# A change to a kernel

A Trainium2 kernel in raw Bass. Each change is traced through the code before it is run; then its result is given, and at the end why.

## The inputs

From the reference program:

~~~python
D_MODEL = 1024
BATCH = 1
SEQ = 256
DEPTH = 1
GLA_HEADS = 4
GLA_DK = 64
GLA_DV = 128
GLA_GATE_RANK = 16
GLA_GATE_TEMP = 16.0
GLA_CHUNK = 64
SWA_HEADS = 8
SWA_KV_HEADS = 2
SWA_HEAD_DIM = 64
SWA_WINDOW = 128
SWA_BLOCK = 128
PEER_HEADS = 8
PEER_N_KEYS = 128
PEER_N_EXPERTS = PEER_N_KEYS * PEER_N_KEYS
PEER_QUERY_DIM = 256
PEER_TOPK = 16
PEER_TOKEN_BLOCK = 128
RMS_EPS = 1e-6
GLA_QK_WIDTH = GLA_HEADS * GLA_DK
GLA_WIDTH = GLA_HEADS * GLA_DV
SWA_WIDTH = SWA_HEADS * SWA_HEAD_DIM
SWA_KV_WIDTH = SWA_KV_HEADS * SWA_HEAD_DIM
MIX_WIDTH = GLA_WIDTH + SWA_WIDTH
IN_WIDTH = 2 * GLA_QK_WIDTH + GLA_WIDTH + GLA_GATE_RANK + GLA_WIDTH + SWA_WIDTH + 2 * SWA_KV_WIDTH
DEPTH_2 = 2
N_HEADS = 8
HEAD_DIM = D_MODEL // N_HEADS
Q_LORA = 256
KV_LORA = 128
IDX_HEADS = 8
IDX_DIM = 64
IDX_TOPK_MAX = 256
N_KV_GROUPS = 2
HEADS_PER_GROUP = N_HEADS // N_KV_GROUPS
CMP_LEN = 32
CMP_STRIDE = 16
CMP_HID = 256
SLC_BLK = 64
N_SLC_MAX = 16
WIN = 512
D_FF = 4 * D_MODEL
Q_BLK = 128
def setup_inputs(seed=0):
    out = dict(first_inputs(seed))
    for name, value in second_inputs(seed + 1).items():
        if name != "x":
            out[name + "_2"] = value
    return out
def setup_inputs(seed=0):
    import zlib
    import numpy as np
    out = dict(_drawn_inputs(seed))
    spreads = {}
    factors = {'norm2_g': 3.291,
     'b_gla_alpha': 2.944,
     'gla_norm_g': 3.818,
     'swa_norm_g': 3.269,
     'g_attn_2': 2.708,
     'g_mlp_2': 15.709,
     'a_g_q_lat_2': 3.11,
     'a_g_kv_lat_2': 8.0,
     'a_g_k_idx_2': 3.164,
     'g_kv_shared_2': 200.0,
     'cmp_pos_k_2': 28.37,
     'g_final_2': 175.449,
     'cmp_pos_v_2': 64.0}
    for name, (base, spread) in spreads.items():
        noise = np.random.default_rng([zlib.crc32(name.encode()), seed]).standard_normal(out[name].shape)
        drawn = base * np.exp(spread * noise) if base else spread * noise
        out[name] = __import__('jax').numpy.asarray(drawn.astype(out[name].dtype))
    for name, factor in factors.items():
        out[name] = (out[name] * factor).astype(out[name].dtype)
    return out
~~~

## The kernel

This version passes the check below. Parts that the changes do not touch are left out, as marked.

~~~python
from contextlib import ExitStack
import concourse.bass as bass
from concourse import mybir
ALU = mybir.AluOpType
ACT = mybir.ActivationFunctionType
F32 = mybir.dt.float32
BF16 = mybir.dt.bfloat16
F32R = mybir.dt.float32r
U32 = mybir.dt.uint32
I32 = mybir.dt.int32
AX = mybir.AxisListType.X
P = 128
# ... lines 13 to 26 left out
NH, HD = 8, 128
# ... lines 28 to 34 left out
_COUNTS = [("w_in", 18), ("w_out", 8), ("peer_q", 16), ("peer_u", 128),
           ("peer_v", 128), ("a_in", 4), ("q_idx", 1), ("uq", 2), ("uk", 1), ("uv", 1), ("a_o", 8), ("mlp0", 64),
           ("kv", 8), ("w2", 1), ("kv_t", 4), ("w1k", 8), ("w1v", 8), ("b_in", 8), ("b_o", 8), ("mlp1", 64)]
# ... lines 38 to 46 left out
_USES = [("w_in", 18), ("w_out", 8), ("peer_q", 16), ("peer_u", 128), ("a_in", 4), ("q_idx", 2), ("a_o", 8),
         ("mlp0", 32), ("kv", 12), ("b_in", 8), ("b_o", 8), ("mlp1", 32)]
# ... lines 49 to 53 left out
for _name, _k in _COUNTS:
    if _name in ("w_out", "peer_q", "peer_u", "peer_v", "a_o", "mlp0", "kv", "w1k", "w1v", "b_in", "b_o", "mlp1"):
# ... lines 56 to 63 left out
XSPLIT = {n: i for i, n in enumerate(["w_out", "a_o", "b_in", "b_o"])}
# ... lines 65 to 78 left out
def attention_units():
    units = [("swa", tt, j + 4 * half, 0, True, True) for tt in range(TT) for j in range(4) for half in range(2)]
    units += [("dsa", tt, h, 0, True, True) for tt in range(TT) for h in range(NH)]
# ... lines 82 to 84 left out
UNITS = attention_units()
SPAN = {k: (min(i for i, u in enumerate(UNITS) if u[0] == k), 1 + max(i for i, u in enumerate(UNITS) if u[0] == k))
        for k in ("swa", "dsa", "nsa")}
OUTNO, _outs = [], {}
for _u in UNITS:
# ... lines 90 to 101 left out
def build(nc, xT_d, c_d, cols_d, ada_d, weights_d, small_d, alpha_d, keys_d, relb_d, onehot_d, sinks_d, fin_row_d, out_d):
    ctx = ExitStack()
    with ctx:
# ... lines 105 to 142 left out
        def area(part, *dims):
# ... lines 144 to 151 left out
            elif len(dims) == 3:
                v = v.rearrange("p (a b c) -> p a b c", b=dims[1], c=dims[2])
            elif len(dims) == 4:
# ... lines 155 to 210 left out
        qT, oT = area("back", NH, T), area("back", NH, T)
# ... lines 212 to 279 left out
        def turned_psum(u):
            at0 = (1024, 1536)[u % 2] if UNITS[u][0] == "nsa" else (512, 1536)[u % 2]
# ... lines 282 to 289 left out
        def keys_of(u):
            return P if UNITS[u][1] == 0 else T
        def tick(g, per_round, base):
            return base if g is None else g * per_round + base
        halves = (slice(0, 512), slice(512, D))
        def split_high(act, name, k, g=None):
            n = SLOT[name] + k
            act.wait_ge(slot_full[n % RING], tick(g, BODY // RING * 16, 16 * (n // RING + 1)))
            act.wait_ge(s["slots_used"], tick(g, BODY, n - 1))
            for half in halves:
                nc.scalar.activation(ring_hi[:, n % 2, half], ring[:, n % RING, half], ACT.Copy).then_inc(s["split_hi"], 1)
        def split_low(eng, api, name, k, g=None):
            n = SLOT[name] + k
            for j, half in enumerate(halves):
                eng.wait_ge(s["split_hi"], tick(g, 2 * BODY, 2 * (SPLIT[name] + k) + j + 1))
                api.tensor_tensor(ring_lo[:, n % RING, half], ring[:, n % RING, half],
                                  ring_hi[:, n % 2, half], ALU.subtract).then_inc(s[LOW[name][0]], 1)
# ... lines 307 to 329 left out
        def _(pool):
# ... lines 331 to 374 left out
            for i in range(2 * PH):
                split_low(pool, nc.gpsimd, "peer_q", i)
            with pool.Fori(0, NKEY // BODY) as g:
                for k in range(BODY):
                    split_low(pool, nc.gpsimd, "peer_u", k, g)
# ... lines 380 to 420 left out
            u0, u1 = SPAN["dsa"]
            for u in range(u0, u1):
                tt, h = UNITS[u][1:3]
# ... lines 424 to 434 left out
            for u in range(*SPAN["nsa"]):
                _, tt, h, b = UNITS[u][:4]
# ... lines 437 to 444 left out
        def _(pe):
# ... lines 446 to 480 left out
            def up_slot(name, k, e, g, per_round, x=None, xs=(Xh, Xl)):
                n = SLOT[name] + k
                pe.wait_ge(s["evacs"], tick(g, per_round, e - 1))
                for c in range(C):
# ... lines 485 to 488 left out
                    last = three(entry(e), n, slice(c * P, (c + 1) * P), xs[0][:, c, :], xs[1][:, c, :], c == 0, c == C - 1)
                last.then_inc(s["slots_used"], 1)
            def raw_slot(name, between):
                n, (xh, xl) = SLOT[name], raw_x[name]
                pe.wait_ge(s["evacs"], USE[name] - 1)
                for c in range(C):
# ... lines 495 to 497 left out
                    last = three(entry(USE[name]), n, slice(c * P, (c + 1) * P), xh[:, c, :], xl[:, c, :], c == 0, c == C - 1)
# ... lines 499 to 508 left out
            def down_slot(name, k, xh, xl, g):
                n = SLOT[name] + k
                for m in range(C):
                    if m % 4 == 0:
                        split_ready(name, k, m // 4, g)
                    last = three(pacc[:, m, :], n, slice(m * P, (m + 1) * P), xh, xl, False, False)
                last.then_inc(s["slots_used"], 1)
            def token_slot(name, k, xh, xl, g):
                n = SLOT[name] + k
                for half, w in enumerate(halves):
                    split_ready(name, k, half, g)
                    for tt in range(TT):
                        out = paccf[:, tt * D + half * 512:tt * D + (half + 1) * 512]
                        rows = slice(tt * P, (tt + 1) * P)
# ... lines 523 to 534 left out
            def attend(kind, query, keys, values, extra=None, between=None):
                u0, u1 = SPAN[kind]
# ... lines 537 to 556 left out
                def products(u):
                    pe.wait_ge(s["att_copied"], u + 1)
                    w = OUTNO[u]
                    if kind != "nsa" or (UNITS[u][5] and (w - NSA_OUT) % 8 >= 2):
                        if w >= 2:
                            pe.wait_ge(s["att_out"], w - 1)
                    elif UNITS[u][4] and (w - NSA_OUT) % 8 < 2:
# ... lines 564 to 568 left out
                    if extra and UNITS[u][5]:
                        pairs = [extra(u)] + pairs
                    for k, (v, p) in enumerate(pairs):
                        last = mm(out, v, p, start=(kind != "nsa" and k == 0 and UNITS[u][4]),
                                  stop=(k == len(pairs) - 1 and UNITS[u][5]), skip_group_check=(kind == "nsa"))
                    last.then_inc(s["att_pv"], 1)
                for step in range(u0, u1 + 4):
                    if between:
                        between(step - u0)
                    if step < u1:
                        scores(step)
                    if u0 <= step - 3 < u1:
                        transposes(step - 3)
                    if u0 <= step - 4 < u1:
# ... lines 583 to 608 left out
            def keys_at(h):
                return slice((h % 2) * 64, (h % 2) * 64 + 64)
            for h in range(GH):
                for c in range(NCHUNK):
                    for i in range(NSUB):
                        rows = slice((c % 2) * 64, (c % 2) * 64 + 64)
# ... lines 615 to 626 left out
            for c in range(3):
                for h in range(GH):
                    rows = slice((c % 2) * 64, (c % 2) * 64 + 64)
# ... lines 630 to 634 left out
            for h in range(GH):
                for c in range(NCHUNK):
                    rows = slice((c % 2) * 64, (c % 2) * 64 + 64)
# ... lines 638 to 653 left out
            def half_rows(u):
                return slice((u % 2) * 64, (u % 2) * 64 + 64)
            def swa_query(u):
                tt, h = UNITS[u][1:3]
# ... lines 658 to 663 left out
            attend("swa", swa_query, swa_keys, swa_values)
# ... lines 665 to 672 left out
            def first_query():
                n, e = SLOT["peer_q"], USE["peer_q"]
                pe.wait_ge(s["evacs"], e - 1)
                for c in range(C):
# ... lines 677 to 679 left out
                    last = three(entry(e), n, slice(c * P, (c + 1) * P), Xh[:, c, :], Xl[:, c, :], c == 0, c == C - 1)
# ... lines 681 to 781 left out
            for i in range(TT * IH):
                tt, h = i // IH, i % IH
                rows = slice((h % 2) * 64, (h % 2) * 64 + 64)
# ... lines 785 to 810 left out
            attend("dsa", lambda u: qa[:, UNITS[u][2], UNITS[u][1] * P:(UNITS[u][1] + 1) * P],
                   lambda u: ckv[:, 0:keys_of(u)], lambda u: (slice(0, P), [ckvT[:, k, :] for k in range(TT)]))
            pe.wait_ge(s["att_out"], OUTNO[SPAN["dsa"][1] - 1] + 1)
            n = SLOT["uv"]
            wait_slot(n)
            for h in range(NH):
                last = mm(pacc[:, h, :], slot(n)[:, h * P:(h + 1) * P], oT[:, h, :], start=True, stop=True)
            last.then_inc(s["slots_used"], 1)
            for i in range(C):
                up_slot("a_o", i, USE["a_o"] + i, None, 0, "a_o" if i == 0 else None)
# ... lines 821 to 834 left out
            def last_rows(name, k):
                n = SLOT[name] + k
                for tt in range(TT):
                    rows = slice(tt * P, (tt + 1) * P)
# ... lines 839 to 846 left out
            def mlp(name):
# ... lines 848 to 853 left out
                if name == "mlp1":
                    residual_rows("b_o")
# ... lines 856 to 886 left out
            for kv in range(2):
# ... lines 888 to 890 left out
                for i in range(8):
                    n = SLOT[name] + i
                    for l in range(4):
                        if l % 2 == 0:
                            split_ready(name, i, l // 2, None)
                        xh, xl, w = xk_h[:, kv, 4 * i + l, :], xk_l[:, kv, 4 * i + l, :], slice(l * HID, (l + 1) * HID)
# ... lines 897 to 924 left out
            for i in range(C):
# ... lines 926 to 928 left out
                elif i == 1:
                    compressed()
                elif i == 3:
# ... lines 932 to 934 left out
                elif i > 3:
                    cmp_scores(i - 1)
            pe.wait_ge(s["vc_ready"], 1)
            def nsa_keys(u):
                _, tt, h, b = UNITS[u][:4]
                return KV[:, (4, 8)[b] + h // 4, 0:keys_of(u)]
            def nsa_values(u):
                _, tt, h, b = UNITS[u][:4]
                return slice(0, P), [KV[:, (6, 10)[b] + h // 4, k * P:(k + 1) * P] for k in range(TT)]
            def nsa_between(i):
                if i == 1:
                    cmp_scores(NH - 1)
                elif i == 4:
                    pe.wait_ge(s["cmp_shifted"], 1)
                elif i == 7:
# ... lines 950 to 955 left out
                elif i == 12:
                    pe.wait_ge(s["cmp_t_copied"], 1)
            attend("nsa", lambda u: qT[:, UNITS[u][2], UNITS[u][1] * P:(UNITS[u][1] + 1) * P], nsa_keys, nsa_values,
                   lambda u: (vcz[:, UNITS[u][2], :], pcT[:, UNITS[u][1], :]), nsa_between)
            pe.wait_ge(s["att_out"], OUTNO[SPAN["nsa"][1] - 1] + 1)
            for i in range(C):
                up_slot("b_o", i, USE["b_o"] + i, None, 0, "b_o" if i == 0 else None)
            mlp("mlp1")
        @block.scalar
        def _(act):
# ... lines 966 to 973 left out
                f(dst, src, ACT.Square).then_inc(s["squares"], 1)
            def root(k, width=D):
                act.wait_ge(s["sums"], k)
                f(R[:, 0:T], pn[:, 0:T], ACT.Sqrt, scale=1.0 / width, bias=eps[:, 0:1]).then_inc(s["roots"], 1)
            def raw_high(name, c):
                col, at0 = raw_gain[name]
                f(raw_x[name][0][:, c, :], XT[:, c, :], ACT.Copy, scale=column(col, at0 + c)).then_inc(s["raw_hi"], 1)
            def raw_square(name, c):
                f(sq[:, c, :], XT[:, c, :], ACT.Square).then_inc(s["raw_sq"], 1)
            def x_high(x, j):
                f(Xh[:, 4 * j:4 * j + 4, :], x, ACT.Copy).then_inc(s["x_hi"], 1)
            def both_high(x):
                for j in range(2):
                    x_high(x[:, 4 * j:4 * j + 4, :], j)
            def evac(n_slot, dst, src, **k):
                act.wait_ge(s["slots_used"], n_slot + 1)
                f(dst, src, k.pop("func", ACT.Copy), **k).then_inc(s["evacs"], 1)
            def attend(kind, out_of, between=None):
                u0, u1 = SPAN[kind]
                Sx, Px, PTx = (Ssw, Psw, PTsw) if kind == "swa" else (Sb, Pb, PTb)
                def exps(u):
                    wid = keys_of(u) + (1 if kind == "swa" else 0)
                    act.wait_ge(s["att_max"], u + 1)
                    if u >= 4:
                        act.wait_ge(s["att_transposed"], u - 3)
                    f(Px[:, u % 4, 0:wid], Sx[:, u % 4, 0:wid], ACT.Exp, bias=stats[:, u % 4:u % 4 + 1],
                      accum_out=stats[:, 4 + u % 4:5 + u % 4]).then_inc(s["att_exp"], 1)
                def copies(u):
                    act.wait_ge(s["att_transposed"], u + 1)
                    if kind == "nsa" and u == u0 + 4:
                        act.wait_ge(s["cmp_t"], 1)
                        f(pcT, paccf[:, 1280:1536].rearrange("p (a b) -> p a b", a=TT), ACT.Copy).then_inc(s["cmp_t_copied"], 1)
                    if u >= 2:
                        act.wait_ge(s["att_pv"], u - 1)
                    f(PTx[:, u % 2, 0:keys_of(u)], turned_psum(u)[:, 0:keys_of(u)],
                      ACT.Copy).then_inc(s["att_copied"], 1)
                def outs(u):
                    if UNITS[u][5]:
                        rows, dst = out_of(u)
                        w = OUTNO[u]
                        act.wait_ge(s["att_pv"], u + 1)
# ... lines 1015 to 1026 stand in the diff
            act.dma_start(XT[:, :, :], xT_d).then_inc(s["x_loaded"], 16)
            act.wait_ge(s["casts_made"], 1)
            act.wait_ge(s["c_loaded"], 16)
            f(cs, cs, ACT.Silu).then_inc(s["c_silu"], 1)
            act.wait_ge(s["x_loaded"], 16)
            squares(XT[:, :, :], sq[:, :, :])
            root(NORM["n1"])
            for h in range(NH):
                act.wait_ge(s["row_psum"], h + 1)
                f(brow[:, h, :], row_bank(h)[:, 0:BROW], ACT.Copy).then_inc(s["row_copied"], 1)
            act.wait_ge(s["xn_ready"], 1)
            for c in range(C):
                act.wait_ge(s["h_scaled"], c + 1)
                f(HTf[:, c, :], HTf[:, c, :], ACT.Identity, bias=mod[:, 2 * c + 1:2 * c + 2],
                  scale=mod[:, 2 * c:2 * c + 1]).then_inc(s["h_chunks"], 1)
            act.wait_ge(s["alr_psum"], 1)
            f(alr[0:16, :], pm[0:16, 0:T], ACT.Copy).then_inc(s["alr_copied"], 1)
            act.wait_ge(s["z_psum"], 1)
            for hp in range(HP):
                last = f(zb[:, hp, :], pn[:, hp * T:(hp + 1) * T], ACT.Identity, bias=column("b_alpha", hp))
            step(last)
            act.wait_ge(s["row_copied"], NH)
            act.dma_start(row_dram.rearrange("h p n -> p h n"), brow).then_inc(s["row_stored"], 16)
            step(f(zab, zb, ACT.Abs))
            step(f(zab, zab, ACT.Exp, scale=-1.0))
            f(zln, zab, ACT.Ln, bias=ones[:, 0:1]).then_inc(s["la_parts"], 1)
            for i in range(18):
                e = USE["w_in"] + i
                src = entry(e)
                n_slot = SLOT["w_in"] + i
                if i < 2:
                    evac(n_slot, qg[:, i, :], src, scale=float(GK) ** -0.5)
                elif i < 4:
                    evac(n_slot, kg[:, i - 2, :], src)
                elif i < 8:
                    evac(n_slot, rs[:, i - 4, :], src, func=ACT.Silu)
                elif i < 12:
                    evac(n_slot, qs[:, i - 8, :], src, scale=float(SD) ** -0.5)
                elif i == 12:
                    evac(n_slot, ks, src)
                elif i < 17:
                    evac(n_slot, vg[:, :, i - 13, :], src.rearrange("p (a b) -> p a b", a=TT))
# ... lines 1069 to 1090 left out
            def swa_out(u):
                r = slice((u % 2) * 64, (u % 2) * 64 + 64)
                return r, os_[r, UNITS[u][2] % 4, UNITS[u][1] * P:(UNITS[u][1] + 1) * P]
            act.wait_ge(s["gla_done"], 1)
            x_high(og, 0)
            split_high(act, "w_out", 0)
            split_high(act, "w_out", 1)
            attend("swa", swa_out)
# ... lines 1099 to 1103 left out
            for i in range(2, C):
                split_high(act, "w_out", i)
                act.wait_ge(s["evacs"], USE["w_out"] + i - 1)
                f(sq[:, i - 2, :], XT[:, i - 2, :], ACT.Square).then_inc(s["h2_sq"], 1)
            split_high(act, "peer_q", 0)
            act.wait_ge(s["evacs"], USE["w_out"] + C - 1)
            f(sq[:, C - 2, :], XT[:, C - 2, :], ACT.Square).then_inc(s["h2_sq"], 1)
            split_high(act, "peer_q", 1)
# ... lines 1112 to 1123 left out
            for i in range(2 * PH):
                if i + 2 < 2 * PH:
                    split_high(act, "peer_q", i + 2)
# ... lines 1127 to 1145 left out
            split_high(act, "peer_u", 0)
            split_high(act, "peer_u", 1)
            with act.Fori(0, GATED_FROM // BODY) as g:
                for k in range(BODY):
                    split_high(act, "peer_u", k + 2, g)
# ... lines 1151 to 1159 left out
            with act.Fori(GATED_FROM // BODY, (GATED_FROM + GROUPS) // BODY) as g:
                for k in range(BODY):
                    split_high(act, "peer_u", k + 2, g)
                    gated_tile(k, slab_psum(k), g)
            act.wait_ge(s["combined"], GROUPS + 2)
            for k in range(GATED_FROM + GROUPS, NKEY):
                if k + 2 < NKEY:
                    split_high(act, "peer_u", k + 2)
                else:
                    value_slice(k + 2 - NKEY)
                    split_high(act, "peer_v", k + 2 - NKEY)
                gated_tile(k, slab_psum(k))
            act.wait_ge(s["weighted"], NKEY - GATED_FROM + 2)
            with act.Fori(0, NKEY // BODY - 1) as g:
                for k in range(BODY):
                    split_high(act, "peer_v", k + 2, g)
                    value_slice(k + 2, g)
            for k in range(NKEY - BODY, NKEY - 2):
                split_high(act, "peer_v", k + 2)
                value_slice(k + 2)
            act.wait_ge(s["acc_done"], 1)
            f(scr[:, 0:D], paccf[:, 0:D], ACT.Copy).then_inc(s["acc_copied"], 1)
            for c in range(C):
                act.wait_ge(s["fin_x"], c + 1)
                f(sq[:, c, :], XT[:, c, :], ACT.Square).then_inc(s["fin_sq"], 1)
            act.wait_ge(s["sums"], NORM["attn0"])
            f(r_own, pu[:, 0, 0:T], ACT.Sqrt, scale=1.0 / D, bias=eps[:, 0:1]).then_inc(s["roots"], 1)
            def latent_square(i):
                act.wait_ge(s["slots_used"], SLOT["a_in"] + i + 1)
                f(sq[:, i, :], latent(i), ACT.Square).then_inc(s["lat_sq"], 1)
            act.wait_ge(s["normed"], NORM["fin"])
            f(r_both, r_both, ACT.Sqrt, scale=1.0 / D, bias=eps[:, 0:1]).then_inc(s["roots"], 1)
            for i in range(4):
                latent_square(i)
            act.wait_ge(s["lat_scaled"], 1)
            f(lat[:, T:3 * T], lat[:, T:3 * T], ACT.Sqrt, scale=1.0 / P, bias=eps[:, 0:1])
            f(lat[:, 0:T], lat[:, 0:T], ACT.Sqrt, scale=1.0 / QL, bias=eps[:, 0:1]).then_inc(s["roots"], 1)
            act.wait_ge(s["widx_psum"], 1)
            f(wi, pm[:, 0:TT * IH].rearrange("p (a b) -> p a b", a=TT), ACT.Copy,
              scale=float(IH) ** -0.5 * float(IDIM) ** -0.5).then_inc(s["widx_copied"], 1)
            for i in range(TT * IH):
                tt = i // IH
                act.wait_ge(s["rel_psum"], i + 1)
                if i >= 4:
                    act.wait_ge(s["rel_added"], i - 3)
                f(rel[:, i % 4, 0:(tt + 1) * P], score_psum(i)[:, 0:(tt + 1) * P], ACT.Relu).then_inc(s["rel_relu"], 1)
            for i in range(2):
                act.wait_ge(s["slots_used"], SLOT["uq"] + i + 1)
                last = f(qT[:, 4 * i:4 * i + 4, :], pacc[:, 4 * i:4 * i + 4, :], ACT.Copy)
            last.then_inc(s["q_copied"], 1)
            act.wait_ge(s["ckv_psum"], 1)
# ... lines 1211 to 1221 stand in the diff
                    raw_high(name, i)
                    raw_square(name, i)
                    if i + 2 < C:
                        split_high(act, product, i + 2)
                    else:
                        split_high(act, name, i + 2 - C)
            def mlp(name, x_no, tiles):
                root(NORM[name])
                def hidden_tile(k, g=None):
                    j, done = k % 4, (k // BODY) * 4 + k % 4
                    act.wait_ge(s["evacs"], tick(g, 4, USE[name] + done + 1))
                    f(act_t[:, j, :], relu_t[:, j, :], ACT.Square)
                    f(act_h[:, j, :], relu_t[:, j, :], ACT.Square).then_inc(s["act_hi"], 1)
                with act.Fori(0, FF // P // 4 - 1) as g:
                    for k in range(BODY):
                        split_high(act, name, k + 2, g)
                        if k < 4:
                            hidden_tile(k, g)
                for k in range(2 * FF // P - BODY, 2 * FF // P):
                    if k + 2 < 2 * FF // P:
                        split_high(act, name, k + 2)
                    if k % BODY < 4:
                        hidden_tile(k)
            after_product("a_o", "mlp0")
            mlp("mlp0", 4, 0)
            split_high(act, "kv", 0)
            for c in range(C):
                act.wait_ge(s["x_chunks"], c + 1)
                raw_high("kv", c)
                raw_square("kv", c)
            split_high(act, "kv", 1)
            root(NORM["attn1"])
            for i in range(2, 8):
                split_high(act, "kv", i)
            for kv in range(2):
                act.wait_ge(s["windows_ready"], 2 * kv + 2)
                f(xk_h[:, kv, :, :], xk[:, kv, :, :], ACT.Copy).then_inc(s["xk_hi"], 1)
            act.wait_ge(s["slots_used"], SLOT["kv"] + 8)
            act.wait_ge(s["normed"], NORM["attn1"])
            both_high(HTb)
            split_high(act, "w1k", 0)
            split_high(act, "w1k", 1)
            act.wait_ge(s["gate_psum"], 1)
            f(gates, paccf[:, 1536:1536 + TT * 24].rearrange("p (a b) -> p a b", a=TT), ACT.Exp, scale=-1.0)\
                .then_inc(s["gate_exp"], 1)
            def hidden(kv):
                act.wait_ge(s["slots_used"], SLOT[("w1k", "w1v")[kv]] + 8)
                f(hgelu[0:2 * NCMP, kv, :], (pm, pn)[kv][0:2 * NCMP, 0:HID], ACT.Gelu_apprx_tanh).then_inc(s["hid_gelu"], 1)
            for i in range(2, 8):
                split_high(act, "w1k", i)
            split_high(act, "w1v", 0)
            split_high(act, "w1v", 1)
            hidden(0)
            for i in range(2, 8):
                split_high(act, "w1v", i)
            split_high(act, "b_in", 0)
            split_high(act, "b_in", 1)
            hidden(1)
            for i in range(C):
                if i + 2 < C:
                    split_high(act, "b_in", i + 2)
                evac(SLOT["b_in"] + i, qT[:, i, :], entry(USE["b_in"] + i), scale=float(HD) ** -0.5)
                if i == 0:
                    act.wait_ge(s["hid_psum"], 1)
                    f(hid.rearrange("p a b c -> p (a b) c"),
                      paccf[:, 1024:1024 + P].rearrange("p (a c) -> p a c", c=32)[:, :, 0:2 * NCMP], ACT.Copy)\
                        .then_inc(s["hid_copied"], 1)
                elif i == 1:
                    act.wait_ge(s["w2_psum"], 1)
# ... lines 1291 to 1299 stand in the diff
                elif i == 21:
                    act.wait_ge(s["att_out"], NSA_OUT + NH)
                    x_high(oT[:, 0:4, :], 0)
            attend("nsa", lambda u: (slice(0, P), oT[:, UNITS[u][2], UNITS[u][1] * P:(UNITS[u][1] + 1) * P]), nsa_between)
            act.wait_ge(s["att_out"], OUTNO[SPAN["nsa"][1] - 1] + 1)
            x_high(oT[:, 4:8, :], 1)
            after_product("b_o", "mlp1")
            mlp("mlp1", 6, 32)
            act.wait_ge(s["roots"], NORM["mlp1"])
            for tt in range(TT):
                act.wait_ge(s["rows_done"], tt + 1)
                f(scratch[:, tt, :], paccf[:, tt * D:(tt + 1) * D], ACT.Square,
                  accum_out=stats[:, tt:tt + 1]).then_inc(s["row_squares"], 1)
                act.wait_ge(s["row_squares"], tt + 1)
                f(stats[:, 4 + tt:5 + tt], stats[:, tt:tt + 1], ACT.Sqrt, scale=1.0 / D, bias=eps[:, 0:1])\
                    .then_inc(s["row_roots"], 1)
        @block.vector
        def _(dve):
            v = nc.vector
            n = [0]
            def step(ins):
                n[0] += 1
                ins.then_inc(s["chain_dve"], 1)
                dve.wait_ge(s["chain_dve"], n[0])
            def x_low(name, x, j):
                dve.wait_ge(s["x_hi"], 2 * XSPLIT[name] + j + 1)
                v.tensor_tensor(Xl[:, 4 * j:4 * j + 4, :], x, Xh[:, 4 * j:4 * j + 4, :], ALU.subtract)\
                    .then_inc(s["x_split"], 1)
            def both_low(name, x):
                for j in range(2):
                    x_low(name, x[:, 4 * j:4 * j + 4, :], j)
            def scaled(dst, src, gains, k, width=T):
                dve.wait_ge(s["roots"], k)
                step(v.reciprocal(R[:, 0:T], R[:, 0:T]))
                for c in range(len(gains)):
                    last = v.scalar_tensor_tensor(dst[:, c, :], src[:, c, :], gains[c], R[:, 0:T], ALU.mult, ALU.mult)
                return last
            def attend(kind, bias, filler=None):
                u0, u1 = SPAN[kind]
                Sx, Px = (Ssw, Psw) if kind == "swa" else (Sb, Pb)
                def logits(u):
                    L = keys_of(u)
                    dve.wait_ge(s["att_scored"], u + 1)
                    if u >= 4:
                        dve.wait_ge(s["att_exp"], u - 3)
                    bias(u, Sx[:, u % 4, 0:L], score_psum(u)[:, 0:L])
                    dve.wait_ge(s["att_biased"], u + 1)
                    wid = L + (1 if kind == "swa" else 0)
                    v.reduce_max(stats[:, u % 4:u % 4 + 1], Sx[:, u % 4, 0:wid], AX, negate=True)\
                        .then_inc(s["att_max"], 1)
                def normed(u):
                    dve.wait_ge(s["att_exp"], u + 1)
                    inverse = v.reciprocal(stats[:, 8 + u % 4:9 + u % 4], stats[:, 4 + u % 4:5 + u % 4])
                    if kind == "nsa":
                        inverse.then_inc(s["att_inverse"], 1)
                        return
                    step(inverse)
                    pr = Px[:, u % 4, 0:keys_of(u)]
                    v.tensor_scalar(pr, pr, stats[:, 8 + u % 4:9 + u % 4], None, ALU.mult).then_inc(s["att_normed"], 1)
                for st in range(u0, u1 + 1):
                    if st < u1:
                        logits(st)
                    if u0 <= st - 1:
                        normed(st - 1)
                    if filler is not None:
                        filler(st - u0)
# ... lines 1366 to 1466 left out
            def swa_bias(u, S, ps):
                tt, h = UNITS[u][1:3]
# ... lines 1469 to 1473 left out
            split_low(dve, v, "w_out", 0)
            split_low(dve, v, "w_out", 1)
            attend("swa", swa_bias, filler=lambda i: modulation(5 * C + i // 2, 1) if i % 2 and i < 2 * C else None)
# ... lines 1477 to 1488 left out
            def raw_residual(product, name):
                for i in range(C):
# ... lines 1491 to 1495 left out
                    if i + 2 < C:
                        split_low(dve, v, product, i + 2)
                    elif i + 2 == C:
                        split_low(dve, v, name, 0)
                raw_low(name, C - 1)
                split_low(dve, v, name, 1)
# ... lines 1502 to 1506 left out
            def residual(name, gate=None):
                for i in range(C):
                    if i + 2 < C:
                        split_low(dve, v, name, i + 2)
# ... lines 1511 to 1526 left out
            for i in range(C):
                if i + 2 < C:
                    split_low(dve, v, "w_out", i + 2)
# ... lines 1530 to 1653 left out
            for k in range(GATED_FROM + GROUPS, NKEY):
                if k + 2 >= NKEY:
                    slice_low(k + 2 - NKEY)
                    split_low(dve, v, "peer_v", k + 2 - NKEY)
                weigh(k, slab_psum(k))
            dve.wait_ge(s["weighted"], NKEY - GATED_FROM + 2)
            with dve.Fori(0, NKEY // BODY - 1) as g:
                for k in range(BODY):
                    split_low(dve, v, "peer_v", k + 2, g)
# ... lines 1663 to 1667 left out
            for k in range(NKEY - BODY, NKEY - 2):
                split_low(dve, v, "peer_v", k + 2)
# ... lines 1670 to 1711 left out
            dve.wait_ge(s["roots"], NORM["lat"])
            step(v.reciprocal(lat[:, 2 * T:3 * T], lat[:, 2 * T:3 * T]))
            v.tensor_tensor(ki, ki, lat[:, 2 * T:3 * T], ALU.mult)
            step(v.reciprocal(lat[:, 0:T], lat[:, 0:T]))
            dve.wait_ge(s["slots_used"], SLOT["q_idx"] + 1)
            for j in range(2):
                v.tensor_tensor(qi[:, 2 * j:2 * j + 2, :], pu[:, (USE["q_idx"] + j) % 2, :].rearrange("p (a b) -> p a b", a=2),
                                strided(lat[:, 0:1], [[0, 2], [1, T]]), ALU.mult).then_inc(s["evacs"], 1)
            v.tensor_tensor(cq, cq, strided(lat[:, 0:1], [[0, 2], [1, T]]), ALU.mult).then_inc(s["q_in"], 1)
            step(v.reciprocal(lat[:, T:2 * T], lat[:, T:2 * T]))
            v.tensor_tensor(ckv, ckv, lat[:, T:2 * T], ALU.mult).then_inc(s["ckv_in"], 1)
            dve.wait_ge(s["widx_copied"], 1)
            for i in range(TT * IH):
                tt, h = i // IH, i % IH
                L = (tt + 1) * P
                dve.wait_ge(s["rel_relu"], i + 1)
                if i % IH:
                    dve.wait_ge(s["rel_added"], i)
                    v.scalar_tensor_tensor(score[:, tt, 0:L], rel[:, i % 4, 0:L], wi[:, tt, h:h + 1], score[:, tt, 0:L],
                                           ALU.mult, ALU.add).then_inc(s["rel_added"], 1)
                else:
                    v.tensor_scalar(score[:, tt, 0:L], rel[:, i % 4, 0:L], wi[:, tt, h:h + 1], None, ALU.mult)\
                        .then_inc(s["rel_added"], 1)
            dve.wait_ge(s["causal_done"], TT)
            for r in range(ITOP // 8):
                for tt in range(TT):
                    L = (tt + 1) * P
                    src = score if r == 0 else work
                    last = v.max(top8[:, tt, :], src[:, tt, 0:L])
                step(last)
                for tt in range(TT):
                    L = (tt + 1) * P
                    src = score if r == 0 else work
                    last = v.match_replace(work[:, tt, 0:L], top8[:, tt, :], src[:, tt, 0:L], -3.0e38)
                step(last)
            dve.wait_ge(s["x_ready"], 2)
            for tt in range(TT):
                L = (tt + 1) * P
                v.tensor_scalar(selb[:, tt, 0:L], work[:, tt, 0:L], -2.0e38, NEG, ALU.is_gt, ALU.mult)\
                    .then_inc(s["chosen"], 1)
            def dsa_bias(u, S, ps):
                tt, h = UNITS[u][1:3]
# ... lines 1754 to 1765 stand in the diff
                v.tensor_copy(stats[:, 0:1], stats[:, 0:1]).then_inc(s["normed"], 1)
                def relu(k, g=None):
                    j, done = k % 4, (k // BODY) * 4 + k % 4
                    dve.wait_ge(s["slots_used"], tick(g, BODY, SLOT[name] + k + 1))
                    v.scalar_tensor_tensor(relu_t[:, j, :], entry(USE[name] + j), 0.0, R[:, 0:T], ALU.max, ALU.mult)\
                        .then_inc(s["evacs"], 1)
                def hidden_low(k, g=None):
                    done = (k // BODY) * 4 + k % 4 + (0 if name == "mlp0" else FF // P)
                    dve.wait_ge(s["act_hi"], tick(g, 4, done + 1))
                    v.tensor_tensor(act_l[:, k % 4, :], act_t[:, k % 4, :], act_h[:, k % 4, :], ALU.subtract)\
                        .then_inc(s["act_tiles"], 1)
                n_slots = 2 * FF // P
                with dve.Fori(0, n_slots // BODY - 1) as g:
                    for j in range(BODY):
                        split_low(dve, v, name, j + 2, g)
                        if j < 4:
                            relu(j, g)
                        if 1 <= j < 5:
                            hidden_low(j - 1, g)
                for j in range(n_slots - BODY, n_slots):
                    if j + 2 < n_slots:
                        split_low(dve, v, name, j + 2)
                    if j % BODY < 4:
                        relu(j)
                    if 1 <= j % BODY < 5:
                        hidden_low(j - 1)
            mlp_out("mlp0", 2)
            split_low(dve, v, "kv", 0)
            dve.wait_ge(s["acc_done"], 2)
            for c in range(C):
                v.tensor_tensor(XT[:, c, :], pacc[:, c, :], XT[:, c, :], ALU.add).then_inc(s["x_chunks"], 1)
                if c:
                    raw_low("kv", c - 1)
            raw_low("kv", C - 1)
            split_low(dve, v, "kv", 1)
            inverse_root(NORM["attn1"])
            def window(i):
                kv, g = i // 2, i % 2
                dve.wait_ge(s["evacs"], USE["kv"] + 4)
                src = strided(KV[:, i, 0:1], [[1, CL], [CS, NCMP]])
                ps = strided(column(("pos_k", "pos_v")[kv]), [[1, CL], [0, NCMP]])
                v.tensor_tensor(xk[:, kv, :, g * NCMP:(g + 1) * NCMP], src, ps, ALU.add).then_inc(s["windows_ready"], 1)
# ... lines 1808 to 1813 left out
            for i in range(8):
                if i + 2 < 8:
                    split_low(dve, v, "kv", i + 2)
# ... lines 1817 to 1832 left out
            split_low(dve, v, "w1k", 0)
            split_low(dve, v, "w1k", 1)
            kv_out(11)
            split_low(dve, v, "w1k", 2)
# ... lines 1837 to 1839 left out
            split_low(dve, v, "w1k", 3)
# ... lines 1841 to 1844 left out
            for i in range(4, 8):
                split_low(dve, v, "w1k", i)
            for i in range(8):
                split_low(dve, v, "w1v", i)
            for i in range(C):
                split_low(dve, v, "b_in", i)
                if i == 2:
                    dve.wait_ge(s["hid_copied"], 1)
                    for j in range(2):
                        for g in range(2):
                            src = strided(hid[:, 1, j, g * NCMP:g * NCMP + 1], [[0, 4], [1, NCMP]])
                            last = v.tensor_copy(hx[:, j, 4 * g:4 * g + 4, 0:NCMP], src)
                    last.then_inc(s["hid_spread"], 1)
                elif i == 3:
                    dve.wait_ge(s["w2_psum"], 1)
                    for h in range(NH):
                        last = v.tensor_scalar(vcz[:, h, :], paccf[:, 512:512 + P], blk[:, h:h + 1], None, ALU.mult)
                    last.then_inc(s["vc_ready"], 1)
            v.memset(cP[:, :, NCMP:16], 0.0)
            def on_blocks(t, k=NCMP):
                return strided(t[:, 0, 0:1], [[16, TT], [0, NH], [1, k]])
            def cmp_shift():
                lg = paccf[:, 0:TT * NH * 16].rearrange("p (a b c) -> p a b c", a=TT, b=NH)[:, :, :, 0:NCMP]
                cS4 = cS.rearrange("p (a b) c -> p a b c", a=TT)
                dve.wait_ge(s["cmp_psum"], 1)
                step(v.tensor_tensor(cS4[:, :, :, 0:NCMP], lg, on_blocks(cbias), ALU.add))
                step(v.reduce_max(cst[:, 0, :], cS[:, :, 0:NCMP], AX))
                v.tensor_tensor(cS[:, :, 0:NCMP], cS[:, :, 0:NCMP], strided(cst[:, 0, 0:1], [[1, TT * NH], [0, NCMP]]),
                                ALU.subtract).then_inc(s["cmp_shifted"], 1)
            def cmp_weights():
                dve.wait_ge(s["cmp_exp"], 1)
                cP4 = cP.rearrange("p (a b) c -> p a b c", a=TT)
                step(v.tensor_tensor(cP4[:, :, :, 0:NCMP], cP4[:, :, :, 0:NCMP], on_blocks(cmask), ALU.mult))
                step(v.tensor_reduce(cst[:, 1, :], cP[:, :, 0:NCMP], AX, ALU.add))
                step(v.tensor_scalar(cst[:, 1, :], cst[:, 1, :], 1e-30, None, ALU.max))
                step(v.reciprocal(cst[:, 2, :], cst[:, 1, :]))
                g0 = strided(gates[:, 0, 0:1], [[3, TT * NH]])
                step(v.tensor_tensor(cst[:, 3, :], cst[:, 2, :], g0, ALU.mult))
                v.tensor_tensor(cP[:, :, 0:NCMP], cP[:, :, 0:NCMP], strided(cst[:, 3, 0:1], [[1, TT * NH], [0, NCMP]]), ALU.mult)\
                    .then_inc(s["cmp_ready"], 1)
            def nsa_bias(u, S, ps):
                L = keys_of(u)
                v.tensor_tensor(S, ps, Bt[:, UNITS[u][2], T - L:T], ALU.add).then_inc(s["att_biased"], 1)
            def nsa_filler(i):
                if i == 0:
# ... lines 1890 to 1899 stand in the diff
            mlp_out("mlp1", 3)
            def rows_out(tt):
                dve.wait_ge(s["row_roots"], tt + 1)
                step(v.reciprocal(stats[:, 8 + tt:9 + tt], stats[:, 4 + tt:5 + tt]))
                for half in halves:
                    v.scalar_tensor_tensor(out_rows[:, tt, half], paccf[:, tt * D + half.start:tt * D + half.stop],
                                           stats[:, 8 + tt:9 + tt], fin_row[:, half], ALU.mult, ALU.mult)\
                        .then_inc(s["out_ready"], 1)
            dve.wait_ge(s["weights_row_loaded"], 16)
            rows_out(0)
            rows_out(1)
def kernel(**inputs):
    import numpy as np
    import concourse.bacc as bacc
    from concourse.bass_utils import run_bass_kernel_spmd
    a = {k: np.asarray(v) for k, v in inputs.items()}
    def tiles(w):
        return w.reshape(C, P, -1, P).transpose(2, 1, 0, 3).reshape(-1, P, D)
    w_in = a["w_in"][0]
    cut = np.cumsum([256, 256, 512, 16, 512, 512, 128, 128])
    qg, kg, vg, alr, rg, qs, ks, vs = np.split(w_in, cut[:-1], axis=1)
    pair = np.array([[j, j + 4] for j in range(4)]).ravel()
    qs = qs.reshape(D, SH, SD)[:, pair].reshape(D, -1)
    w_out = a["w_out"][0]
    w_out = np.concatenate([w_out[:512], w_out[512:].reshape(SH, SD, D)[pair].reshape(512, D)])
    swa_g = a["swa_norm_g"][0].reshape(SH, SD)[pair].reshape(-1)
    u = a["peer_u"][0].reshape(NKEY, NKEY, C, P).transpose(1, 3, 2, 0).reshape(NKEY, P, D)
    v = a["peer_v"][0].reshape(NKEY, NKEY, D).transpose(1, 0, 2)
    a_in = a["a_w_in_2"][0]
    kidx = a_in[:, 384:448]
    a_tiles = tiles(np.concatenate([a_in[:, :384], kidx, kidx], axis=1))
    def rows2(w):
        return w.reshape(2, P, -1, 512).transpose(2, 1, 0, 3).reshape(-1, P, D)
    def mlp(l):
        up = tiles(a["w_up_2"][l]).reshape(-1, 4, P, D)
        down = a["w_down_2"][l].reshape(-1, 4, P, D)
        return np.concatenate([up, down], axis=1).reshape(-1, P, D)
    def w1(w):
        return w.reshape(8, 4, P, HID).transpose(0, 2, 1, 3).reshape(8, P, D)
    w2 = np.concatenate([w.reshape(2, P, P).transpose(1, 0, 2).reshape(P, 256)
                         for w in (a["cmp_w2_k_2"], a["cmp_w2_v_2"])] + [np.zeros((P, 512), np.float32)], axis=1)[None]
# ... lines 1941 to 1980 left out
~~~

## The check

Each version is built for the chip and then run in the instruction-level simulator with its race detector on. The run must end, and the outputs must be finite and agree with the reference within bounds. A version can fail by a data race, a semaphore race, a deadlock, NaN or inf, wrong values, a read of memory that it has not written, or a refusal by the build. The simulator fills memory that was never written with NaN and refuses most reads of bytes that still belong to an earlier tile. The race detector takes semaphore waits and drains, with what follows from them, as order. Queue order serves between TensorE's matmuls and transposes, except in the row-tile case below; on another engine it does not order a compute instruction's write after an earlier compute instruction's read, whatever the distance. It also counts as data races, when nothing orders them, two engines on one PSUM bank and 32-partition quadrant, reads included; two matmuls from different row tiles of one tiling mode into one bank and quadrant; and two Pool instructions in which different Q7 cores both read or both write the same 16 partitions, the cores being counted from each operand's start partition. A wait on an engine's compute instruction covers its earlier compute instructions. Most reads of SBUF or PSUM bytes last written under another tensor's name are refused, padding included.

## Change 1, to the kernel above

~~~diff
--- before.py
+++ after.py
@@ -1015,12 +1015,12 @@
                         f(dst, out_psum(w, rows), ACT.Copy)\
                             .then_inc(s["att_out"], 1)
                 for st in range(u0, u1 + 5):
-                    if st < u1:
-                        exps(st)
                     if u0 <= st - 3 < u1:
                         copies(st - 3)
                     if u0 <= st - 5 < u1:
                         outs(st - 5)
+                    if st < u1:
+                        exps(st)
                     if between:
                         between(st - u0)
             act.dma_start(cs, c_d.partition_broadcast(P)).then_inc(s["c_loaded"], 16)
@@ -1211,11 +1211,12 @@
             f(ckvT, pn[:, 0:T].rearrange("p (a b) -> p a b", a=TT), ACT.Copy).then_inc(s["ckv_copied"], 1)
             act.wait_ge(s["slots_used"], SLOT["uk"] + 1)
             f(qa, pacc[:, :, :], ACT.Copy, scale=float(HD) ** -0.5).then_inc(s["qabs_copied"], 1)
-            split_high(act, "a_o", 0)
-            attend("dsa", lambda u: (slice(0, P), oT[:, UNITS[u][2], UNITS[u][1] * P:(UNITS[u][1] + 1) * P]))
+            def dsa_between(i):
+                if i == 10 or i == 12:
+                    split_high(act, "a_o", i // 2 - 5)
+            attend("dsa", lambda u: (slice(0, P), oT[:, UNITS[u][2], UNITS[u][1] * P:(UNITS[u][1] + 1) * P]), dsa_between)
             act.wait_ge(s["slots_used"], SLOT["uv"] + 1)
             both_high(pacc)
-            split_high(act, "a_o", 1)
             def after_product(product, name):
                 for i in range(C):
                     act.wait_ge(s["evacs"], USE[product] + i + 1)
@@ -1291,9 +1292,9 @@
                     f(kc, paccf[:, 0:2 * NCMP], ACT.Copy).then_inc(s["kc_copied"], 1)
                 elif i == 2:
                     f(spare[:, 0:1], eps[:, 0:1], ACT.Exp)
-            split_high(act, "b_o", 0)
-            split_high(act, "b_o", 1)
             def nsa_between(i):
+                if i == 10 or i == 12:
+                    split_high(act, "b_o", i // 2 - 5)
                 if i == 1:
                     act.wait_ge(s["cmp_shifted"], 1)
                     f(cP, cS, ACT.Exp).then_inc(s["cmp_exp"], 1)
@@ -1754,12 +1755,13 @@
                 L = keys_of(u)
                 dve.wait_ge(s["att_prebias"], u - SPAN["dsa"][0] + 1)
                 v.tensor_tensor(S, ps, S, ALU.add).then_inc(s["att_biased"], 1)
-            split_low(dve, v, "a_o", 0)
-            attend("dsa", dsa_bias)
+            def dsa_filler(i):
+                if i == 12 or i == 14:
+                    split_low(dve, v, "a_o", i // 2 - 6)
+            attend("dsa", dsa_bias, filler=dsa_filler)
             dve.wait_ge(s["x_ready"], 3)
             v.tensor_copy(stats[:, 0:1], stats[:, 0:1]).then_inc(s["normed"], 2)
             both_low("a_o", pacc)
-            split_low(dve, v, "a_o", 1)
             raw_residual("a_o", "mlp0")
             def mlp_out(name, k):
                 inverse_root(NORM[name])
@@ -1890,10 +1892,10 @@
                     cmp_shift()
                 elif i == 2:
                     cmp_weights()
+                elif i == 12 or i == 14:
+                    split_low(dve, v, "b_o", i // 2 - 6)
                 elif i == 23:
                     x_low("b_o", oT[:, 0:4, :], 0)
-            split_low(dve, v, "b_o", 0)
-            split_low(dve, v, "b_o", 1)
             attend("nsa", nsa_bias, filler=nsa_filler)
             x_low("b_o", oT[:, 4:8, :], 1)
             raw_residual("b_o", "mlp1")
~~~

### Trace

**Step 1. The hunks in order.**
- ACT `attend`: `exps(st)` moves behind `copies(st-3)` and `outs(st-5)`. It touches `Px`, `stats`, `PTx`, the turned PSUM, `att_exp`, `att_copied` and `att_out`, in all three kinds.
- ACT dsa: `split_high(act, "a_o", 0)` moves from before the attention to `between` index 10, and part 1 moves from after the `uv` wait to index 12. It touches `ring`, `ring_hi`, `slot_full`, `slots_used`, `split_hi`.
- ACT nsa: both `b_o` high splits move to indices 10 and 12.
- DVE dsa: `split_low` for `a_o` 0 and 1 moves to filler indices 12 and 14. It touches `ring_lo`, `split_hi` and the low-split semaphore.
- DVE nsa: `split_low` for `b_o` moves to filler indices 12 and 14.

**Step 2. Does the reordering in `attend` close a cycle?** At step st, ACT now first waits for `att_transposed >= st-2` (`copies(st-3)`), then for `att_pv >= st-4` (`outs(st-5)`), and only then for `att_max >= st+1`.
- First trips, swa: u0 = 0, and at st = 0, 1, 2 only `exps` runs. At st = 3, `copies(0)` needs the transpose of unit 0. PE issues it at its own step 3, after `scores(3)`. That transpose needs the probabilities of unit 0, which need `exps(0)`, already issued, and DVE's `normed(0)`.
- DVE reaches `normed(0)` at its st = 1 after `logits(1)`, which asks nothing of `exps(3)`.
- Middle trip, st = 8: `copies(5)` needs unit 5, whose exponential was issued at st = 5. DVE's `logits(8)` needs `att_exp >= 5`, so units 0 to 4, all issued.
- `outs(3)` needs `att_pv >= 4`, from `products(3)` at PE step 7. That wants `att_copied >= 4`, which `copies(3)` gave at ACT step 6.
- Last: st = 16 to 20 has no `exps`, so the order there is unchanged.
The bodies of PE's `scores` and `transposes` are left out, but no printed wait reaches back to the delayed `exps(st)`.

**Step 3. Do the moved exponentials overwrite live data?** `exps(u)` writes `Px[:, u % 4]` and `stats[:, 4 + u % 4]`. Its wait `act.wait_ge(s["att_transposed"], u - 3)` still covers unit u-4, and the `att_max` wait is kept. `att_max` of unit u follows DVE's `normed(u-2)`, past the reciprocal that read unit u-4's sum. Both waits moved with the call, so no protection was lost.

**Step 4. Split `a_o` part 0 at dsa index 10.** `_COUNTS` lists `("uk", 1), ("uv", 1), ("a_o", 8)`, so `uv` is immediately before `a_o`. Call U = `SLOT["uv"]`, so `SLOT["a_o"]` = U+1. The assignment itself is among the lines left out. The printed old code agrees with it: part 1 stood after `act.wait_ge(s["slots_used"], SLOT["uv"] + 1)`. For part 0, n = U+1, and `act.wait_ge(s["slots_used"], tick(g, BODY, n - 1))` with g None asks for U. The slots 0 to U-1 end with `uk`, and ACT has already waited for `slots_used >= SLOT["uk"] + 1` = U before the attention. This part passes at once, apart from the slot's DMA.

**Step 5. Split `a_o` part 1 at dsa index 12.** `i // 2 - 5` is 1, so n = U+2 and the wait asks for `slots_used >= U+1`. Who supplies the increment from U to U+1? It is the PE after its attention:

`pe.wait_ge(s["att_out"], OUTNO[SPAN["dsa"][1] - 1] + 1)`
then eight `mm` with `slot(n)` of `uv`, then `last.then_inc(s["slots_used"], 1)`.

The swa units number 2·4·2 = 16 and the dsa units 2·8 = 16, so `SPAN["dsa"]` is (16, 32). Every one of these has `True, True`, so each has its own output. The PE wait therefore asks for 32 outputs.

**Step 6. What has ACT given by then?** Index 12 is st = 28. In that trip `copies(25)`, `outs(23)` and `exps(28)` run before `between(12)`. After `outs(23)`, `att_out` has 24 increments. Units 24 to 31 get theirs from `outs` at st = 29 to 36, all behind the blocked wait on the same queue. Printed increments of `att_out` come only from ACT's `outs`. So ACT waits for `slots_used` U+1, PE needs `att_out` 32 before it gives that, and `att_out` cannot pass 24.

**Step 7. Could another increment of `slots_used` lift the count?** One is given per slot consumed. The value must be U when `uk` ends, and the code after the attention uses U+1 as the proof that `uv`'s product is ready for `both_high(pacc)`. An extra one in between would break that meaning. PE's dsa call passes no `between` or `extra`, so it consumes no slot inside. The cycle does not depend on timing.

**Step 8. The DVE side.** The filler index runs 0 to 16. At 12, `split_low(..., "a_o", 0)` waits for part 0's `split_hi`, which ACT gave at index 10. At 14 it waits for part 1's `split_hi`, which never comes, so DVE stops too. This follows from step 5.

**Step 9. The `b_o` pair.** `b_in` is directly before `b_o` in `_COUNTS`. Part 1 asks for `slots_used >= SLOT["b_o"]`, meaning all eight `b_in` slots. PE consumes those before `attend("nsa", ...)`, so this move has no such cycle. The DVE fillers at 12 and 14 follow ACT's indices 10 and 12. ACT at index 12 needs unit u0+12's maximum, which DVE issues before its filler at 12. No operand's engine or shape changes anywhere.

**Step 10. Weighing.** The reorder of `exps` and the nsa moves hold on the printed waits. The dsa move of `a_o` part 1 places a wait for `uv`'s consumption inside the loop whose outputs must precede it. Nothing found earlier gives a race or an unwritten read. The forecast is a hang in the dsa attention at ACT index 12, on every schedule.

Verdict before the run: it deadlocks (chance of passing: 2 in 100).

### Result

The version deadlocked.

~~~text
DeadlockException: Deadlock detected!
simulate(): machine quiescent with 12 timeline(s) still parked — deadlock:
  Core 0: PE waits for ACT, ACT waits for PE.
  The program has branches, so an instruction said to be still to come may never run.
  Core 0: PE is stuck at I-3266 (EventSemaphore, just before kernel.py:572): att_copied (Sem153) is 26 and must be >= 27. ACT I-7218 (Activation, kernel.py:972) would add 1, but comes 3 instructions after I-7214, where ACT is stuck; 37 more instructions would add to it.
  Core 0: ACT is stuck at I-7214 (Activation, kernel.py:300): slots_used (Sem119) is 306 and must be >= 307. PE I-3316 (Matmult, kernel.py:817) would add 1, but comes 39 instructions after I-3266, where PE is stuck; 92 more instructions would add to it.
  Core 0: SP is stuck at I-11224 (FusedRegOps, just before kernel.py:322): slots_used (Sem11
~~~

## Trying a fix

Steps 5 and 6 found this. ACT's wait for `slots_used` 307 is `a_o` part 1's, held at 306; the PE matmul supplying it lies behind `att_copied` 27. Part 1's high split must follow the `uv` wait, and its low split must leave DVE's filler. The message is cut at SP.

~~~diff
--- before.py
+++ after.py
@@ -1213,9 +1213,10 @@
             f(qa, pacc[:, :, :], ACT.Copy, scale=float(HD) ** -0.5).then_inc(s["qabs_copied"], 1)
             def dsa_between(i):
-                if i == 10 or i == 12:
-                    split_high(act, "a_o", i // 2 - 5)
+                if i == 10:
+                    split_high(act, "a_o", 0)
             attend("dsa", lambda u: (slice(0, P), oT[:, UNITS[u][2], UNITS[u][1] * P:(UNITS[u][1] + 1) * P]), dsa_between)
             act.wait_ge(s["slots_used"], SLOT["uv"] + 1)
             both_high(pacc)
+            split_high(act, "a_o", 1)
             def after_product(product, name):
                 for i in range(C):
@@ -1757,10 +1758,11 @@
                 v.tensor_tensor(S, ps, S, ALU.add).then_inc(s["att_biased"], 1)
             def dsa_filler(i):
-                if i == 12 or i == 14:
-                    split_low(dve, v, "a_o", i // 2 - 6)
+                if i == 12:
+                    split_low(dve, v, "a_o", 0)
             attend("dsa", dsa_bias, filler=dsa_filler)
             dve.wait_ge(s["x_ready"], 3)
             v.tensor_copy(stats[:, 0:1], stats[:, 0:1]).then_inc(s["normed"], 2)
             both_low("a_o", pacc)
+            split_low(dve, v, "a_o", 1)
             raw_residual("a_o", "mlp0")
             def mlp_out(name, k):
~~~

Inside the dsa loop only part 0 remains, whose wait asks for 306, already reached. Part 1 returns to its places in the passing kernel, after `both_high` and `both_low`, so the order and totals of `split_hi` are kept. The nsa attention has not yet run with the new order; its `b_o` slots wait only for `b_in`, consumed before it, and ACT's splits precede DVE's. A left-out wait there is the remaining, small risk. Chance of passing: 92 in 100.

The patched version passed the check.

The run confirms that the two hunks together cure the deadlock, and that the `exps` reorder and the nsa moves pass in the simulator; the patched version was not run on a chip. The patch gives up moving `a_o` part 1 into the dsa loop. No hunk was tested alone. The forecast's "wait only for `b_in`" is false: `split_high` also waits on `slot_full`, and `split_low` on `split_hi`.

## Why change 1 failed

The rule comes from the code: a wait that stands ahead of outputs the loop still owes must not need a slot that PE consumes only after those outputs. Before the change, part 1 stood behind ACT's wait for `SLOT["uv"] + 1`, and its low half behind DVE's attention.

A chip would hang as well. The cycle is made of the program's own semaphore waits, and the Trainium skill calls the ScalarE queue strict FIFO, so no later copy can pass the blocked activation.

The trace in hindsight. The verdict of a deadlock was right, and steps 5 and 6 decided it: the `uv` slot, ACT index 12 and 24 outputs all recount.

Step 8 is false where it says "At 14 it waits for part 1's `split_hi`". At st = 30 DVE runs `normed(29)` before the filler, and that needs `att_exp >= 30`. Only 29 exponentials exist, so filler 14 is never reached.

Step 6 names the wait for 32 outputs as PE's obstacle. That wait does close a cycle, but PE parks earlier, in `products(26)`.

Step 4 inferred the slot layout from `_COUNTS`, since the assignment is left out; the counts in the message fit it. Step 9 did not show PE's `b_in` code. ACT's printed `evac` waits close it, and the patched version keeps that move and passes. The same pass supports steps 2 and 3.

To carry over. When a wait for a consumed slot is moved into a pipelined loop on an in-order queue, find the instruction that gives the last count it needs, and check that this instruction does not itself come after the loop's remaining outputs.
